# A change to a kernel

A Trainium2 kernel in Tile. Each change is traced through the code before it is run; then its result is given, and at the end why.

## The inputs

From the reference program:

~~~python
D_MODEL = 1024
BATCH = 1
SEQ = 256
DEPTH = 2
CTX_LEN = 256
GRID_W = 64
HEAD_DIM = 64
NA_HEADS = 6
NA_WIN_H = 8
NA_WIN_W = 16
NA_QBLK_W = 16
NA_KBLK_W = NA_QBLK_W + NA_WIN_W
SW_HEADS = 6
SW_KV_HEADS = 2
SW_WINDOW = 128
SW_BLOCK = 128
CONV_DIM = 256
CONV_WIDTH = 31
D_FF = 2816
ROPE_BASE = 10000.0
EPS = 1e-6
NEG_INF = -1e30
N_BRANCH = 3
N_MOD = 9
A_DIM = NA_HEADS * HEAD_DIM
B_Q_DIM = SW_HEADS * HEAD_DIM
B_KV_DIM = SW_KV_HEADS * HEAD_DIM
IN_DIM = 3 * A_DIM + B_Q_DIM + 2 * B_KV_DIM + 2 * CONV_DIM + N_BRANCH * D_MODEL
SPLIT_POINTS = (A_DIM, 2 * A_DIM, 3 * A_DIM, 3 * A_DIM + B_Q_DIM,
                3 * A_DIM + B_Q_DIM + B_KV_DIM, 3 * A_DIM + B_Q_DIM + 2 * B_KV_DIM,
                3 * A_DIM + B_Q_DIM + 2 * B_KV_DIM + 2 * CONV_DIM)
kernel_name = 'hybrid_natten_swa_conformer_prefix_dit_block'
_drawn_inputs = setup_inputs
def setup_inputs(seed: int = 0) -> dict:
    key = jax.random.key(seed)
    ks = jax.random.split(key, 32)
    f32 = jnp.float32
    D = D_MODEL
    nrm = lambda k, shape, fan_in: jax.random.normal(k, shape, f32) * fan_in ** -0.5
    small = lambda k, shape, s: jax.random.normal(k, shape, f32) * s
    return {
        'x': jax.random.normal(ks[0], (BATCH, SEQ, D), f32),
        'c': jax.random.normal(ks[1], (BATCH, D), f32),
        'ctx': jax.random.normal(ks[2], (BATCH, CTX_LEN, D), f32),
        'c_ctx': jax.random.normal(ks[3], (D,), f32),
        'w_ada': nrm(ks[4], (DEPTH, D, N_MOD * D), D),
        'b_ada': small(ks[5], (DEPTH, N_MOD * D), 0.02),
        'norm_g': 1.0 + small(ks[6], (DEPTH, 3, D), 0.05),
        'w_ffn1_gu': nrm(ks[7], (DEPTH, D, 2 * D_FF), D),
        'w_ffn1_down': nrm(ks[8], (DEPTH, D_FF, D), D_FF),
        'w_ffn2_gu': nrm(ks[9], (DEPTH, D, 2 * D_FF), D),
        'w_ffn2_down': nrm(ks[10], (DEPTH, D_FF, D), D_FF),
        'w_in': nrm(ks[11], (DEPTH, D, IN_DIM), D),
        'b_gate': small(ks[12], (DEPTH, N_BRANCH * D), 0.02),
        'na_rpb': small(ks[13], (DEPTH, NA_HEADS, 2 * NA_WIN_H - 1, 2 * NA_WIN_W - 1), 0.1),
        'sw_sink': small(ks[14], (DEPTH, SW_HEADS), 0.5),
        'conv_dw_w': nrm(ks[15], (DEPTH, CONV_WIDTH, CONV_DIM), CONV_WIDTH),
        'conv_dw_b': small(ks[16], (DEPTH, CONV_DIM), 0.02),
        'conv_ln_g': 1.0 + small(ks[17], (DEPTH, CONV_DIM), 0.05),
        'conv_ln_b': small(ks[18], (DEPTH, CONV_DIM), 0.02),
        'w_out_a': nrm(ks[19], (DEPTH, A_DIM, D), A_DIM),
        'w_out_b': nrm(ks[20], (DEPTH, B_Q_DIM, D), B_Q_DIM),
        'w_out_c': nrm(ks[21], (DEPTH, CONV_DIM, D), CONV_DIM),
        'w_out': nrm(ks[22], (DEPTH, D, D), D),
        'final_g': 1.0 + small(ks[23], (D,), 0.05),
    }
def setup_inputs(seed=0):
    import zlib
    import numpy as np
    out = dict(_drawn_inputs(seed))
    spreads = {}
    factors = {'b_gate': 8.0,
     'na_rpb': 8.0,
     'sw_sink': 8.0,
     'conv_dw_b': 7.482,
     'conv_ln_g': 3.814,
     'conv_ln_b': 8.0}
    for name, (base, spread) in spreads.items():
        noise = np.random.default_rng([zlib.crc32(name.encode()), seed]).standard_normal(out[name].shape)
        drawn = base * np.exp(spread * noise) if base else spread * noise
        out[name] = __import__('jax').numpy.asarray(drawn.astype(out[name].dtype))
    for name, factor in factors.items():
        out[name] = (out[name] * factor).astype(out[name].dtype)
    return out
~~~

## The kernel

This version passes the check below. Parts that the changes do not touch are left out, as marked.

~~~python
from collections import deque
from contextlib import ExitStack
from itertools import cycle
import numpy as np
import concourse.bass as bass
import concourse.tile as tile
from concourse import mybir
from concourse._compat import with_exitstack
F32 = mybir.dt.float32
F32R = mybir.dt.float32r
AF = mybir.ActivationFunctionType
ALU = mybir.AluOpType
AX = mybir.AxisListType
P = 128
D = 1024
KD = 8
NX = 256
NT = 512
DEPTH = 2
DFF = 2816
KF = 22
GRID_W = 64
WIN_W = 16
HD = 64
CONV_W = 31
CPAD = CONV_W // 2
EPS = 1e-6
NEG = -1e30
NMOD = 9
MT = NMOD * KD
QSCALE = HD ** -0.5
QA, KA, VA, QB, KB, VB, U, GT = 0, 384, 768, 1152, 1536, 1664, 1792, 2304
QB_ORDER = (0, 3, 1, 4, 2, 5)
V_C = 0
V_BADA = V_C + 2 * KD
V_NG = V_BADA + DEPTH * MT
V_FG = V_NG + DEPTH * 3 * KD
V_BG = V_FG + KD
V_CW = V_BG + DEPTH * 24
V_CB = V_CW + DEPTH * 2 * CONV_W
V_LG = V_CB + DEPTH * 2
V_LB = V_LG + DEPTH * 2
V_SK = V_LB + DEPTH * 2
V_N = V_SK + DEPTH * 6
C_COS = 0
C_SIN = C_COS + NX
C_MSW = C_SIN + NX
C_N = C_MSW + 3 * NX
SEG = NX + 2 * CPAD
PH_N = C_N + 2 * 2 * SEG
NQ = NX + 2
WB, WS = 8, 4
W_AHEAD = 3
N_AFTER = 300
N_EARLY = 2
N_WT = DEPTH * (2 * (2 * KF * KD + KD * KF) + 42 * KD + KD * (3 + 3 + 2) + KD * KD)
ADA_W = (KF - 2) * 2 * KD + 6 * KF
ADA_END = (48, 88, 128)
N_ADA = DEPTH * MT - 16
N_SLOTS = 62
LOOKAHEAD = 1
N_TAP = 3
N_TB = 2
N_RAWP = 4
N_WLP = 7
N_WHP = 8
N_YF = 1
N_ROT = 2
N_PF = 4
N_PT = 8
N_POOL = 2
CV_V = (1, 1)
CV_RATE = ((1, 2), (2, 5))
N_FIRST = {0: 3, 1: 7, 2: 5}
@with_exitstack
def dit_block_kernel(ctx, tc, xT, vec, ident_d, const, crow, gfin, rpb, ws, ada0, adaT, out):
    nc = tc.nc
    cpool = ctx.enter_context(tc.tile_pool(name="cpool", bufs=1))
    rawp = ctx.enter_context(tc.tile_pool(name="rawp", bufs=N_RAWP))
    whp = ctx.enter_context(tc.tile_pool(name="whp", bufs=N_WHP))
    wlp = ctx.enter_context(tc.tile_pool(name="wlp", bufs=N_WLP))
    slots = ctx.enter_context(tc.tile_pool(name="slots", bufs=N_SLOTS))
    small = ctx.enter_context(tc.tile_pool(name="small", bufs=8))
    psum = ctx.enter_context(tc.tile_pool(name="psum", bufs=8, space=bass.MemoryType.PSUM))
    plan = []
    uid = [0]
    def nm(s):
        uid[0] += 1
        return f"{s}_{uid[0]}"
    def S(dt=F32, name="s"):
        return slots.tile([P, 2 * NQ], dt, tag="s", name=nm(name))
    def S2(name):
        return S(F32R, name + "h"), S(F32R, name + "l")
    def ring(n, dt, name):
        return cycle([S(dt, name) for _ in range(n)])
    def PS(name="ps"):
        return psum.tile([P, NT], F32, tag="ps", name=nm(name))
    def f32(ap):
        return ap.bitcast(F32)
    def split(hi, lo, src):
        nc.scalar.activation(out=hi, in_=src, func=AF.Copy)
        nc.vector.tensor_tensor(out=lo, in0=src, in1=f32(hi), op=ALU.subtract)
    hx, hc = slice(0, NX), slice(NX, NT)
    half = (hx, hc)
    vt = cpool.tile([P, V_N], F32, name="vt")
    nc.scalar.dma_start(vt, vec)
    R = [cpool.tile([P, NT], F32, name=f"R{k}") for k in range(KD)]
    for k in range(KD):
        nc.sync.dma_start(R[k], xT[:, k, :])
    ident = cpool.tile([P, P], F32, name="ident")
    nc.scalar.dma_start(ident, ident_d)
    ones = cpool.tile([P, P], F32, name="ones")
    nc.vector.memset(ones, 1.0)
    onesC = cpool.tile([P, P], F32, name="onesC")
    nc.vector.memset(onesC, 1.0 / 256)
    oneD = cpool.tile([P, 1], F32, name="oneD")
    nc.vector.memset(oneD, 1.0 / D)
    eps = cpool.tile([P, 1], F32, name="eps")
    nc.vector.memset(eps, EPS)
    pick = cpool.tile([4, 2], F32, name="pick")
    nc.vector.tensor_tensor(out=pick, in0=ident[:4, 0:2], in1=ident[:4, 2:4], op=ALU.add)
    spare = cpool.tile([P, 1], F32, name="spare")
    junk = cpool.tile([P, NT], F32, name="junk")
    cs = S(name="cs")[:, :KD * 32].rearrange("p (k s) -> p k s", s=32)
    nc.gpsimd.memset(cs, 0.0)
    nc.scalar.activation(
        out=cs[:, :, 0:2], in_=vt[:, V_C:V_C + 2 * KD].rearrange("p (k s) -> p k s", s=2), func=AF.Silu
    )
    def phase():
        return cpool.tile([P, PH_N], F32, tag="phase", name=nm("phase"))
    mod, modA, modG = [], [], []
    for l in range(DEPTH):
        mod.append(cpool.tile([P, MT, 2], F32, name=f"mod{l}"))
        modA.append(cpool.tile([P, 3, KD, 2], F32, name=f"modA{l}"))
        modG.append(cpool.tile([P, 3, KD, 2], F32, name=f"modG{l}"))
    def shift(l, br, k, s):
        return mod[l][:, 3 * br * KD + k, s:s + 1]
    def mod_chunk(l, ch, ks=slice(0, KD)):
        br, what = divmod(ch, 3)
        n = ks.stop - ks.start
        src = mod[l][:, ch * KD + ks.start:ch * KD + ks.stop, :]
        if what == 1:
            tmp = small.tile([P, KD, 2], F32, tag="modt", name=nm("modt"), bufs=2)
            nc.vector.tensor_scalar(out=tmp[:, :n], in0=src, scalar1=1.0, scalar2=None, op0=ALU.add)
            o = V_NG + (l * 3 + br) * KD
            nc.vector.tensor_tensor(
                out=modA[l][:, br, ks], in0=tmp[:, :n],
                in1=vt[:, o + ks.start:o + ks.stop].unsqueeze(2).to_broadcast([P, n, 2]), op=ALU.mult,
            )
        elif what == 2:
            nc.vector.tensor_scalar(
                out=modG[l][:, br], in0=src, scalar1=0.5, scalar2=None, op0=ALU.mult
            )
    def ada_load(ch, h):
        raws = [S(name="araw") for _ in range(KD)]
        for k in range(KD):
            nc.sync.dma_start(raws[k][:, :NT], ada0[ch, h, k])
        return raws
    def ada_first(ch, raws):
        for h in range(2):
            pa = PS("ada")
            for k in range(KD):
                raw = raws[h][k]
                for j in range(4):
                    nc.tensor.matmul(
                        pa[32 * j:32 * j + 32, :P], cs[:, k, :], raw[:, j * P:(j + 1) * P],
                        start=(k == 0), stop=(k == KD - 1),
                    )
                if k < KD - 1:
                    yield
            sa = S(name="adas")
            nc.vector.tensor_copy(sa[:, :P], pa[:, :P])
            pt = PS("adat")
            nc.tensor.transpose(pt[:, :P], sa[:, :P], ident)
            ks = slice(4 * h, 4 * h + 4)
            o = V_BADA + ch * KD
            nc.vector.tensor_tensor(
                out=mod[0][:, ch * KD + ks.start:ch * KD + ks.stop, :],
                in0=pt[:, :P].rearrange("p (j q) -> p j q", q=32)[:, :, 0:2],
                in1=vt[:, o + ks.start:o + ks.stop].unsqueeze(2).to_broadcast([P, 4, 2]), op=ALU.add,
            )
            mod_chunk(0, ch, ks)
            yield
    class Ada:
        def __init__(self):
            self.n = 0
            self.rows = None
        def enter(self, late):
            self.rows = phase()[:, :2 * D].rearrange("p (s k) -> p s k", s=2)
            nc.vector.tensor_copy(self.rows[:, 0, 0:1], late)
            nc.gpsimd.dma_start(self.rows, crow.unsqueeze(0).to_broadcast([P, 2, D]))
            nc.scalar.activation(out=self.rows, in_=self.rows, func=AF.Silu)
        def run(self, n):
            for _ in range(n):
                l, t = divmod(self.n + 16, MT)
                if t % KD == 0:
                    self.acc = small.tile([P, KD, 2, 2], F32, tag="macc", name=nm("macc"), bufs=2)
                raw = rawp.tile([P, D], F32, tag="raw", name=nm("araw"))
                nc.sync.dma_start(raw, adaT[self.n])
                for s in range(2):
                    for h in range(2):
                        c = slice(h * NT, (h + 1) * NT)
                        nc.vector.tensor_tensor_reduce(
                            out=junk, in0=raw[:, c], in1=self.rows[:, s, c], scale=1.0, scalar=0.0,
                            op0=ALU.mult, op1=ALU.add, accum_out=self.acc[:, t % KD, s, h:h + 1],
                        )
                self.n += 1
                if t % KD == KD - 1:
                    c = slice(t + 1 - KD, t + 1)
                    m = mod[l][:, c, :]
                    nc.vector.tensor_tensor(out=m, in0=self.acc[..., 0], in1=self.acc[..., 1], op=ALU.add)
                    o = V_BADA + l * MT
                    nc.vector.tensor_tensor(
                        out=m, in0=m, in1=vt[:, o + c.start:o + c.stop].unsqueeze(2).to_broadcast([P, KD, 2]),
                        op=ALU.add,
                    )
                    mod_chunk(l, t // KD)
    ada = Ada()
    class Stream:
        def __init__(self):
            self.pos = 0
            self.made = 0
            self.ahead = 0
            self.blks = deque()
            self.raws = deque()
            self.loaded = 0
        def load(self):
            raw = rawp.tile([P, WB * P], F32, tag="raw", name=nm("raw"))
            nc.sync.dma_start(raw, ws[self.loaded])
            self.raws.append(raw)
            self.loaded += 1
        def make(self):
            o = self.made % WB * P
            if o == 0:
                if not self.raws:
                    self.load()
                self.raw = self.raws.popleft()
            hi = whp.tile([P, WS * P], F32R, tag="wh", name=nm("wh"))
            lo = wlp.tile([P, WS * P], F32R, tag="wl", name=nm("wl"))
            split(hi, lo, self.raw[:, o:o + WS * P])
            self.made += WS
            self.blks.append((hi, lo))
        def one(self, name, l, r, c):
            i = self.pos
            self.pos += 1
            plan.append((name, l, r, c))
            if i % WS == 0:
                if i:
                    self.blks.popleft()
                while self.made < min(i + (1 + self.ahead) * WS, N_WT):
                    self.make()
            o = (i % WS) * P
            return self.blks[0][0][:, o:o + P], self.blks[0][1][:, o:o + P]
        def col(self, name, l, c, n=KD):
            return [self.one(name, l, k * P, c) for k in range(n)]
        def wide(self, name, l, r, cs):
            o = (self.pos % WS) * P
            for c in cs:
                self.one(name, l, r, c)
            n = len(cs)
            return self.blks[0][0][:, o:o + n * P], self.blks[0][1][:, o:o + n * P]
    W = Stream()
    def mm3(ps, w, x, start, stop):
        (wh, wl), (xh, xl) = w, x
        nc.tensor.matmul(ps, wh, xh, start=start, stop=False)
        nc.tensor.matmul(ps, wh, xl, start=False, stop=False)
        nc.tensor.matmul(ps, wl, xh, start=False, stop=stop)
    def steps(ps, wts, xs, sl):
        n = len(wts)
        for k in range(n):
            mm3(ps[:, sl], wts[k], (xs[k][0][:, sl], xs[k][1][:, sl]), k == 0, k == n - 1)
            yield
    def gemm(*a):
        for _ in steps(*a):
            pass
    def inv_root(groups, nt, unit):
        pt = PS("sums")
        for t in range(nt):
            for i, g in enumerate(groups):
                nc.tensor.matmul(
                    pt[:, t:t + 1], g[:, t * P:(t + 1) * P], unit, start=i == 0, stop=i == len(groups) - 1
                )
        sd = small.tile([P, 4], F32, tag="sd", name=nm("sd"), bufs=2)
        nc.scalar.activation(out=sd[:, :nt], in_=pt[:, :nt], func=AF.Sqrt, bias=eps)
        nc.vector.reciprocal(out=sd[:, :nt], in_=sd[:, :nt])
        return sd
    def inv_rms(groups, nq, unit, out, new=S):
        nt = nq // P
        sd = inv_root(groups, nt, unit)
        dg = new(name="diag")
        for t in range(nt):
            nc.vector.tensor_scalar(
                out=dg[:, t * P:(t + 1) * P], in0=ident, scalar1=sd[:, t:t + 1], scalar2=None, op0=ALU.mult
            )
        yield
        pb = PS("rstd")
        nc.tensor.matmul(pb[:, :nq], ones, dg[:, :nq], start=True, stop=True)
        rs = new(name="rs")
        nc.scalar.activation(out=rs[:, :nq], in_=pb[:, :nq], func=AF.Copy)
        out.append(rs)
    class Norm:
        def __init__(self, l, br, sets):
            self.l, self.br, self.sets = l, br, sets
            self.nq = NX * len(sets)
            self.n_first = N_FIRST[len(sets)]
            self.Q = [None] * KD
            self.sq = None
            self.rs = None
            self.H = None
        def square(self, k, eng=None):
            full = slice(0, self.nq)
            sq = S(name="sq")
            nc.scalar.activation(out=sq[:, full], in_=R[k][:, full], func=AF.Square)
            if k == 0:
                self.sq = sq
                return
            if eng is None:
                eng = nc.vector if k == KD - 1 else nc.gpsimd
            a = self.sq
            eng.tensor_tensor(out=a[:, full], in0=a[:, full], in1=sq[:, full], op=ALU.add)
        def scale(self, k):
            l, br, n = self.l, self.br, len(self.sets)
            qh, ql = S2("q")
            for s in self.sets:
                A = modA[l][:, br, k, s:s + 1]
                q = slice(NQ * s, NQ * s + NX)
                nc.scalar.activation(out=qh[:, q], in_=R[k][:, half[s]], func=AF.Identity, scale=A)
                nc.vector.scalar_tensor_tensor(
                    out=ql[:, q], in0=R[k][:, half[s]], scalar=A, in1=f32(qh[:, q]),
                    op0=ALU.mult, op1=ALU.subtract,
                )
            b = mod[l][:, 3 * br * KD + k, :n].unsqueeze(2).to_broadcast([P, n, 2])
            bh, bl = (t.rearrange("p (s c) -> p s c", c=NQ)[:, :n, NX:] for t in (qh, ql))
            nc.scalar.activation(out=bh, in_=b, func=AF.Copy)
            nc.vector.tensor_tensor(out=bl, in0=b, in1=f32(bh), op=ALU.subtract)
            self.Q[k] = (qh, ql)
        def tile(self, k):
            self.square(k)
            self.scale(k)
        def first(self, fns, n):
            wts = [f() for f in fns[:n]]
            pss = [[PS("f") for _ in self.sets] for _ in wts]
            gen, res = None, []
            at = (2, 3) if len(self.sets) == 2 else (3, 6)
            for k in range(KD):
                if k == at[0]:
                    gen = inv_rms([self.sq], self.nq, oneD, res)
                if k in at:
                    next(gen, None)
                for i, w in enumerate(wts):
                    for s in self.sets:
                        self.on_q(pss[i][s], w, k, s)
            self.rs = res[0]
            self.H = []
            self.hidden(range(4))
            out = [self.parts(p) for p in pss]
            self.hidden(range(4, KD))
            for f in fns[n:]:
                w = f()
                p = [PS("f") for _ in self.sets]
                for k in range(KD):
                    for s in self.sets:
                        self.on_q(p[s], w, k, s)
                out.append(self.parts(p))
            return out
        def on_q(self, ps, w, k, s):
            q = slice(NQ * s, NQ * (s + 1))
            mm3(ps[:, :NQ], w[k], (self.Q[k][0][:, q], self.Q[k][1][:, q]), k == 0, k == KD - 1)
        def parts(self, p):
            out = []
            t = S(name="fs")
            for s in self.sets:
                b = small.tile([P, 1], F32, tag="fb", name=nm("fb"), bufs=16)
                nc.vector.tensor_copy(b, p[s][:, NX:NX + 1])
                sl = half[s]
                nc.vector.tensor_tensor(out=t[:, sl], in0=p[s][:, :NX], in1=self.rs[:, sl], op=ALU.mult)
                out.append((t[:, sl], sl, b))
            return out
        def hidden(self, ks):
            l, br = self.l, self.br
            full = slice(0, self.nq)
            for k in ks:
                h, lo = S2("H")
                t = S(name="nt")
                self.H.append((h, lo))
                if k >= KD - N_POOL:
                    nc.gpsimd.tensor_tensor(out=t[:, full], in0=R[k][:, full], in1=self.rs[:, full], op=ALU.mult)
                    for s in self.sets:
                        nc.scalar.activation(
                            out=t[:, half[s]], in_=t[:, half[s]], func=AF.Identity,
                            bias=shift(l, br, k, s), scale=modA[l][:, br, k, s:s + 1],
                        )
                    split(h[:, full], lo[:, full], t[:, full])
                    continue
                for s in self.sets:
                    sl = half[s]
                    nc.vector.scalar_tensor_tensor(
                        out=t[:, sl], in0=R[k][:, sl], scalar=modA[l][:, br, k, s:s + 1], in1=self.rs[:, sl],
                        op0=ALU.mult, op1=ALU.mult,
                    )
                for s in self.sets:
                    sl, B = half[s], shift(l, br, k, s)
                    nc.scalar.activation(out=h[:, sl], in_=t[:, sl], func=AF.Identity, bias=B)
                    nc.vector.scalar_tensor_tensor(
                        out=lo[:, sl], in0=t[:, sl], scalar=B, in1=f32(h[:, sl]), op0=ALU.add, op1=ALU.subtract,
                    )
    def traced():
        return len(nc.cur_bb.bb.instructions)
    def in_order(begin, end, n):
        prev = {}
        for j, i in enumerate(list(nc.cur_bb.bb.instructions)[begin:end + n], begin):
            if i.engine in prev:
                tc.add_manual_dep(i, prev[i.engine], mybir.DependencyInfo(
                    mybir.DependencyClass.NoSync, mybir.DependencyReason.DATA), reason="in_order")
            if j < end:
                prev[i.engine] = i.name
    class FirstNorm(Norm):
        def scale(self, k):
            qh, ql = S2("q")
            for s in self.sets:
                A, sl = modA[0][:, 0, k, s:s + 1], half[s]
                nc.scalar.activation(out=qh[:, sl], in_=R[k][:, sl], func=AF.Identity, scale=A)
                nc.vector.scalar_tensor_tensor(
                    out=ql[:, sl], in0=R[k][:, sl], scalar=A, in1=f32(qh[:, sl]),
                    op0=ALU.mult, op1=ALU.subtract,
                )
            self.Q[k] = (qh, ql)
        def first(self, fns, n):
            self.begin = traced()
            return self.blocks(fns)
        def done(self):
            in_order(self.begin, self.end, N_AFTER)
        def blocks(self, fns):
            wts, pss, gens, res = [], [], [], []
            def block():
                wts.append(fns[len(wts)]())
                pss.append(PS("f"))
                gens.append(steps(pss[-1], wts[-1], self.Q, slice(0, NT)))
            def go(gen, n=1):
                for _ in range(n):
                    next(gen, None)
            raws = [ada_load(1, 0)]
            for k in range(KD):
                self.square(k, nc.vector)
            W.load()
            W.load()
            raws.append(ada_load(1, 1))
            chunk = ada_first(1, raws)
            go(chunk, 2)
            norm = inv_rms([self.sq], self.nq, oneD, res)
            go(norm)
            go(chunk, 6)
            for k in range(4):
                if k % 2 == 0:
                    W.make()
                self.scale(k)
            block()
            for k in range(4):
                go(chunk)
                go(gens[0])
            block()
            for k in range(4):
                go(chunk)
                go(gens[1])
            zero = [ada_load(0, 0)]
            W.load()
            zero.append(ada_load(0, 1))
            zero = ada_first(0, zero)
            for k in range(4, KD):
                self.scale(k)
                go(zero)
            go(norm)
            self.rs = res[0]
            self.H = []
            for gen in gens:
                for _ in range(4):
                    go(zero)
                    go(gen)
                go(gen)
            block()
            self.hidden(range(4))
            for _ in gens[-1]:
                go(zero)
            go(zero, KD)
            b = mod[0][:, :KD, :]
            bb = cpool.tile([P, KD, 4], F32R, name="bb")
            split(bb[:, :, 0:2], bb[:, :, 2:4], b)
            pb = PS("fb")
            n = len(wts)
            for i, w in enumerate(wts):
                for k in range(KD):
                    for j in range(2):
                        nc.tensor.matmul(
                            pb[:4, i * P:(i + 1) * P], bb[:, k, :], w[k][j],
                            start=k == 0 and j == 0, stop=k == KD - 1 and j == 1)
            br = S(name="br")
            nc.vector.tensor_copy(br[:4, :n * P], pb[:4, :n * P])
            for _ in range(N_EARLY):
                W.make()
            self.end = traced()
            self.hidden(range(4, KD))
            pc = PS("fc")
            for i in range(n):
                nc.tensor.matmul(pc[:, 2 * i:2 * i + 2], br[:4, i * P:(i + 1) * P], pick, start=True, stop=True)
            sb = small.tile([P, 2 * n], F32, tag="sb", name=nm("sb"), bufs=1)
            nc.vector.tensor_copy(sb, pc[:, :2 * n])
            out = []
            for i, ps in enumerate(pss):
                t = S(name="fs")
                nc.vector.tensor_tensor(out=t[:, :NT], in0=ps, in1=self.rs[:, :NT], op=ALU.mult)
                out.append([(t[:, half[s]], half[s], sb[:, 2 * i + s:2 * i + s + 1]) for s in self.sets])
            return out
    def residual(l, br, f, ps, sets):
        for s in sets:
            nc.vector.scalar_tensor_tensor(
                out=R[f][:, half[s]], in0=ps[:, half[s]], scalar=modG[l][:, br, f, s:s + 1], in1=R[f][:, half[s]],
                op0=ALU.mult, op1=ALU.add,
            )
    def project(l, br, name, xs, sets, nxt, bg=lambda f: 0):
        for f in range(KD):
            ps = PS("pr")
            gemm(ps, W.col(name, l, f * P, len(xs)), xs, slice(0, NX * len(sets)))
            residual(l, br, f, ps, sets)
            nxt(f)
            if f == KD - 2:
                nc.scalar.activation(out=spare, in_=R[f][:, 0:1], func=AF.Sqrt, bias=eps, scale=0.0)
            ada.run(bg(f))
    def ffn(l, br, norm, nxt, ada_end=None):
        name = "w_ffn1" if br == 0 else "w_ffn2"
        sets = norm.sets
        full = slice(0, NX * len(sets))
        cols = [c for i in range(KF) for c in (i * P, DFF + i * P)]
        nf = norm.n_first
        todo = cols[nf:]
        pend = norm.first([lambda c=c: W.col(name + "_gu", l, c) for c in cols[:nf]], 3)
        if ada_end:
            ada.enter(mod[l][:, 3 * br * KD, 0:1])
        n0 = ada.n
        def bg(i):
            if not ada_end or i < 2:
                return 0
            at = min(i - 1, KF - 2) * 2 * KD + max(i + 1 - KF, 0) * KF
            return n0 + (ada_end - n0) * min(at, ADA_W) // ADA_W - ada.n
        G = []
        for i in range(KF):
            while len(pend) < 2:
                ps = PS("g")
                gemm(ps, W.col(name + "_gu", l, todo.pop(0)), norm.H, full)
                pend.append([(ps[:, full], full, None)])
            a, b = pend.pop(0), pend.pop(0)
            gh, gl = S2("g")
            g = S(name="g")
            if len(a) < len(b):
                ps, sl, _ = a[0]
                a = [(ps[:, half[s]], half[s], None) for s in sets]
            if len(b) < len(a):
                ps, sl, _ = b[0]
                b = [(ps[:, half[s]], half[s], None) for s in sets]
            for pa, pb in zip(a, b):
                sl = pa[1]
                if pa[2] is None:
                    nc.scalar.activation(out=g[:, sl], in_=pa[0], func=AF.Silu)
                else:
                    t, _, bias = pa
                    nc.scalar.activation(out=g[:, sl], in_=t, func=AF.Silu, bias=bias)
                if pb[2] is None:
                    nc.vector.tensor_tensor(out=g[:, sl], in0=pb[0], in1=g[:, sl], op=ALU.mult)
                else:
                    t, _, bias = pb
                    nc.vector.scalar_tensor_tensor(
                        out=g[:, sl], in0=t, scalar=bias, in1=g[:, sl], op0=ALU.add, op1=ALU.mult)
            split(gh[:, full], gl[:, full], g[:, full])
            G.append((gh, gl))
            ada.run(bg(i))
        if isinstance(norm, FirstNorm):
            norm.done()
        project(l, br, name + "_down", G, sets, nxt, lambda f: bg(KF + f))
    def middle(l, norm, nxt):
        last = l == DEPTH - 1
        full = slice(0, NT)
        qs = hx if last else full
        nst = 1 if last else 2
        sets = [0] if last else [0, 1]
        nu = 2 if last else 3
        def pair(name):
            if not last:
                return S2(name)
            t = S(F32R, name)
            return t[:, hx], t[:, hc]
# ... lines 590 to 596 left out
        def w_in(c):
            return W.col("w_in", l, c)
        cols = [KA + j * P for j in range(3)] + [U + 256, U]
        fb = norm.first([lambda c=c: w_in(c) for c in cols], 3)
        rows = (slice(0, HD), slice(HD, P))
        ka = []
        for parts in fb[:3]:
            kh, kl = S2("ka")
            for t, sl, b in parts:
                nc.scalar.activation(out=kh[:, sl], in_=t, func=AF.Identity, bias=b)
                nc.vector.scalar_tensor_tensor(
                    out=kl[:, sl], in0=t, scalar=b, in1=f32(kh[:, sl]), op0=ALU.add, op1=ALU.subtract)
            ka.append((kh, kl))
        sg = S(name="sg")
        for s, (pg, pu) in enumerate(zip(fb[3][:nst], fb[4])):
            t, sl, b = pg
            nc.vector.tensor_scalar(out=b, in0=b, scalar1=0.5, scalar2=None, op0=ALU.mult)
            nc.scalar.activation(out=sg[:, sl], in_=t, func=AF.Tanh, bias=b, scale=0.5)
            nc.gpsimd.tensor_scalar(
                out=sg[:, sl], in0=sg[:, sl], scalar1=1.0, scalar2=1.0, op0=ALU.mult, op1=ALU.add)
# ... lines 617 to 619 left out
        H = norm.H
        def block(c, sl):
            ps = PS("b")
            for _ in steps(ps, w_in(c), H, sl):
                yield
            return ps
        def now(gen):
            while True:
                try:
                    next(gen)
                except StopIteration as e:
                    return e.value
        pg = now(block(U + 256 + P, qs))
        sg = S(name="sg")
        nc.scalar.activation(out=sg[:, qs], in_=pg[:, qs], func=AF.Tanh, scale=0.5)
        pu = now(block(U + P, qs))
        nc.vector.scalar_tensor_tensor(
            out=hp[:, 1, :nst, CPAD:CPAD + NX],
# ... lines 638 to 641 left out
        def after(n, fn):
            due.append([n * (2 if last else 1), fn])
        def tick(n=1):
            for d in due:
                d[0] -= n
            while due and due[0][0] <= 0:
                due.pop(0)[1]()
        def flush():
            while due:
                due.pop(0)[1]()
        yc = []
        def conv():
            accs = [S(name="cacc") for _ in range(2)]
            cw = small.tile([P, 2 * CONV_W], F32, tag="cw", name=nm("cw"), bufs=1)
            o = V_CW + l * 2 * CONV_W
            nc.vector.tensor_scalar(
                out=cw, in0=vt[:, o:o + 2 * CONV_W], scalar1=0.5, scalar2=None, op0=ALU.mult)
            def wide(t):
                return t[:, qs].rearrange("p (s t) -> p s t", t=NX)
            for j in range(CONV_W):
                for c in range(2):
                    acc, o = accs[c], c * CONV_W + j
                    x, w = hp[:, c, :nst, j:j + NX], cw[:, o:o + 1]
                    if j == 0:
                        ob = V_CB + l * 2 + c
                        nc.vector.tensor_scalar(
                            out=wide(acc), in0=x, scalar1=w, scalar2=vt[:, ob:ob + 1], op0=ALU.mult, op1=ALU.add)
                    else:
                        nc.vector.scalar_tensor_tensor(
                            out=wide(acc), in0=x, scalar=w, in1=wide(acc), op0=ALU.mult, op1=ALU.add)
                    yield
            taps = ring(N_TAP, F32, "ctap")
            sq, res = [], []
            gen = []
            def new(name):
                return next(taps)
            def mean():
                pm = PS("cmean")
                for c in range(2):
                    nc.tensor.matmul(pm[:, qs], onesC, accs[c][:, qs], start=c == 0, stop=c == 1)
                for c in range(2):
                    nc.vector.tensor_tensor(out=accs[c][:, qs], in0=accs[c][:, qs], in1=pm[:, qs], op=ALU.subtract)
                    q = new("csq")
                    nc.scalar.activation(out=q[:, qs], in_=accs[c][:, qs], func=AF.Square)
                    sq.append(q)
                after(14, sums)
            def sums():
                gen.append(inv_rms(sq, qs.stop, onesC[:, 0:1], res, new))
                next(gen[0])
                after(14, rest)
            def rest():
                next(gen[0], None)
                for c in range(2):
                    t = accs[c]
                    og, ob = V_LG + l * 2 + c, V_LB + l * 2 + c
                    nc.vector.scalar_tensor_tensor(
                        out=t[:, qs], in0=t[:, qs], scalar=vt[:, og:og + 1], in1=res[0][:, qs],
                        op0=ALU.mult, op1=ALU.mult,
                    )
                    nc.gpsimd.tensor_scalar(
                        out=t[:, qs], in0=t[:, qs], scalar1=1.0, scalar2=vt[:, ob:ob + 1], op0=ALU.mult, op1=ALU.add)
                    g = new("cg")
                    nc.scalar.activation(out=g[:, qs], in_=t[:, qs], func=AF.Tanh, scale=0.5)
                    nc.vector.scalar_tensor_tensor(
                        out=t[:, qs], in0=g[:, qs], scalar=1.0, in1=t[:, qs], op0=ALU.add, op1=ALU.mult)
                    h, lo = pair("yc")
                    nc.scalar.activation(out=h[:, qs], in_=t[:, qs], func=AF.Copy, scale=0.5)
                    nc.vector.scalar_tensor_tensor(
                        out=lo[:, qs], in0=t[:, qs], scalar=0.5, in1=f32(h[:, qs]), op0=ALU.mult, op1=ALU.subtract)
                    yc.append((h, lo))
            after(10, mean)
        cv = conv()
        def run(gen, n):
            for _ in range(n):
                if next(gen, "end") == "end":
                    return
# ... lines 718 to 724 left out
        V = [[S(F32R, "v") for _ in range(2)] for _ in range(4)]
# ... lines 726 to 730 left out
        def query(j):
            ps = yield from block(QA + j * P, qs)
            qh, ql = pair("q")
            nc.scalar.activation(out=qh[:, qs], in_=ps[:, qs], func=AF.Copy, scale=-QSCALE)
            nc.vector.scalar_tensor_tensor(
                out=ql[:, qs], in0=ps[:, qs], scalar=-QSCALE, in1=f32(qh[:, qs]),
                op0=ALU.mult, op1=ALU.subtract)
            qa.append((qh, ql))
        def rope(ps, scale, sl):
            z, t = next(rots), next(rots)
            nc.scalar.activation(out=z[:, sl], in_=ps[:, sl], func=AF.Copy, scale=scale)
            for i in range(4):
                r, o = slice(i * 32, (i + 1) * 32), slice((i ^ 1) * 32, ((i ^ 1) + 1) * 32)
                nc.vector.scalar_tensor_tensor(
                    out=t[r, hx], in0=ps[o, hx], scalar=scale, in1=sinT[r], op0=ALU.mult, op1=ALU.mult)
            nc.gpsimd.tensor_tensor(out=z[:, hx], in0=z[:, hx], in1=cosT, op=ALU.mult)
            nc.gpsimd.tensor_tensor(out=z[:, hx], in0=z[:, hx], in1=t[:, hx], op=ALU.add)
            return z
        def key_b():
            ps = yield from block(KB, full)
            z = rope(ps, 1.0, full)
            kh, kl = S2("kb")
            split(kh[:, full], kl[:, full], z[:, full])
            kb.append((kh, kl))
        def query_b(j):
            ps = PS("qb")
            yield from steps(ps, [W.one("w_in_qb", l, k * P, j) for k in range(KD)], H, qs)
            z = rope(ps, -QSCALE, qs)
            qh, ql = pair("qx")
            split(qh[:, qs], ql[:, qs], z[:, qs])
            qb.append((qh, ql))
        M = [None] * KD
        gates, halves = {}, []
        def gate(b, f):
            pg = yield from block(GT + b * D + f * P, qs)
            if halves:
                g = halves.pop()
            else:
                t = S(name="gate")
                g = t[:, qs]
                if last:
                    halves.append(t[:, hc])
            o = b * KD + f
            nc.scalar.activation(out=g, in_=pg[:, qs], func=AF.Tanh, bias=hb[:, o:o + 1], scale=0.5)
            gates[b, f] = g
# ... lines 776 to 803 left out
        hb = small.tile([P, 24], F32, tag="hb", name=nm("hb"), bufs=2)
        o = V_BG + l * 24
        nc.vector.tensor_scalar(out=hb, in0=vt[:, o:o + 24], scalar1=0.5, scalar2=None, op0=ALU.mult)
        nsink = small.tile([P, 6], F32, tag="nsink", name=nm("nsink"), bufs=2)
        o = V_SK + l * 6
        nc.vector.tensor_scalar(out=nsink, in0=vt[:, o:o + 6], scalar1=-1.0, scalar2=None, op0=ALU.mult)
        class Pair:
            def __init__(self, kind, j):
                self.kind, self.j = kind, j
                self.tb = None
                self.pf = {}
                self.p = [{} for _ in range(2)]
            def bias(self):
                if self.kind or self.tb is not None:
                    return
                self.tb = []
                for s in range(2):
                    t = next(tbs)
                    v = t[:, :6 * GRID_W]
                    nc.scalar.dma_start(v, rpb[l, 2 * self.j + s])
                    nc.scalar.activation(out=v, in_=v, func=AF.Copy, scale=-1.0)
                    self.tb.append(t)
# ... lines 826 to 838 left out
            def soft(self, u, pss):
                self.pf[u] = [self.soft_one(u, s, ps) for s, ps in enumerate(pss)]
            def soft_one(self, u, s, ps):
                pf = next(pfs)
                st = small.tile([P, 8], F32, tag="st", name=nm("st"))
# ... lines 844 to 921 left out
        npv = [0]
        def chain(*gens):
            for g in gens:
                yield from g
        ahead = {b: [(b, f) for f in range(KD)] for b in range(3)}
        def some(b, n):
            out, ahead[b][:n] = ahead[b][:n], []
            return [gate(*bf) for bf in out]
# ... lines 930 to 939 left out
        def taps(n):
            a, b = CV_RATE[l]
            if n * a % b < a:
                run(cv, 1)
        def step(n):
            nonlocal done
            for _ in range(n):
                done += 1
                if next(fill, "end") == "end":
                    flush()
                    return
                taps(done)
                tick()
        us = [(h, u) for h in (Pair(kind, j) for kind in range(2) for j in range(3)) for u in range(nu)]
        us[0][0].bias()
        for n, _ in enumerate(chain(query(0), query(1))):
            taps(n)
        LA = LOOKAHEAD
        N = len(us)
        W.ahead = W_AHEAD
# ... lines 960 to 981 left out
        W.ahead = 0
# ... lines 983 to 987 left out
    def held(fn, k):
        if put_off:
            f, j = put_off.pop()
            f(j)
        if fn:
            put_off.append((fn, k))
    both = [0, 1]
    norm = FirstNorm(0, 0, both)
    norm.n_first = N_FIRST[0]
# ... lines 997 to 1000 left out
        norm, nxt = nxt, Norm(l, 2, [0] if last else both)
        middle(l, norm, nxt.tile)
        norm = nxt
# ... lines 1004 to 1013 left out
            def final(k):
                nxt.square(k)
                pt = PS("fin")
                for t in range(2):
                    nc.tensor.transpose(pt[:, t * P:(t + 1) * P], R[k][:, t * P:(t + 1) * P], ident)
                for t in range(2):
                    h, c = divmod(k * P, NT)
                    nc.vector.tensor_tensor(
                        out=fin[t][h][:, c:c + P], in0=pt[:, t * P:(t + 1) * P],
                        in1=gf[:, k * P:(k + 1) * P], op=ALU.mult)
            ffn(l, 2, norm, lambda k: held(final, k))
            held(None, None)
    sd = inv_root([nxt.sq], 2, oneD)
# ... lines 1027 to 1036 left out
def feature_tiles(v):
    v = np.asarray(v)
    return np.ascontiguousarray(v.reshape(-1, P).T)
# ... lines 1040 to 1059 left out
    xT = np.ascontiguousarray(tok.T.reshape(KD, P, NT).transpose(1, 0, 2))
    cc = np.stack([a["c"][0], a["c_ctx"]], axis=-1)
    cvec = np.ascontiguousarray(cc.reshape(KD, P, 2).transpose(1, 0, 2)).reshape(P, 2 * KD)
    cw = a["conv_dw_w"].reshape(DEPTH, CONV_W, 2, P).transpose(3, 0, 2, 1).reshape(P, -1)
    sink = np.broadcast_to(a["sw_sink"].reshape(1, -1), (P, DEPTH * 6))
    vec = np.concatenate(
        [cvec, feature_tiles(a["b_ada"]), feature_tiles(a["norm_g"]), feature_tiles(a["final_g"]),
         feature_tiles(a["b_gate"]), cw, feature_tiles(a["conv_dw_b"]), feature_tiles(a["conv_ln_g"]),
         feature_tiles(a["conv_ln_b"]), sink], axis=1)
# ... lines 1069 to 1099 left out
SHAPES = {
# ... lines 1101 to 1103 left out
def program(nc):
    args = [nc.dram_tensor(f"in_{n}_dram", s, F32, kind="ExternalInput").ap() for n, s in SHAPES.items()]
    out = nc.dram_tensor("out_0_dram", (NX, D), F32, kind="ExternalOutput").ap()
    with tile.TileContext(nc) as tc:
        return dit_block_kernel(tc, *args, out)
def kernel(**inputs):
    import concourse.bacc as bacc
    from concourse.bass_utils import run_bass_kernel_spmd
    nc = bacc.Bacc("TRN2", target_bir_lowering=False, num_devices=1)
    plan = program(nc)
    arrays = {f"in_{k}_dram": v for k, v in pack(inputs, plan).items()}
    r = run_bass_kernel_spmd(nc, [arrays], core_ids=[0])
    return r.results[0]["out_0_dram"].reshape(1, NX, D)
~~~

## The check

Each version is built for the chip and then run in the instruction-level simulator with its race detector on. The run must end, and the outputs must be finite and agree with the reference within bounds. A version can fail by a data race, a semaphore race, a deadlock, NaN or inf, wrong values, a read of memory that it has not written, or a refusal by the build. The simulator fills memory that was never written with NaN and refuses most reads of bytes that still belong to an earlier tile. Tile gives a tile its slot at its first write; tiles of one tag take their slots in the order in which the code first writes them, while other ready work may be reordered; a deadlock over slots is found when the kernel is built.

## Change 1, to the kernel above

~~~diff
--- before.py
+++ after.py
@@ -71,7 +71,7 @@
 N_POOL = 2
 CV_V = (1, 1)
 CV_RATE = ((1, 2), (2, 5))
-N_FIRST = {0: 3, 1: 7, 2: 5}
+N_FIRST = {0: 4, 1: 7, 2: 5}
 @with_exitstack
 def dit_block_kernel(ctx, tc, xT, vec, ident_d, const, crow, gfin, rpb, ws, ada0, adaT, out):
     nc = tc.nc
@@ -103,10 +103,9 @@
     hx, hc = slice(0, NX), slice(NX, NT)
     half = (hx, hc)
     vt = cpool.tile([P, V_N], F32, name="vt")
-    nc.scalar.dma_start(vt, vec)
+    nc.scalar.dma_start(vt[:, :V_BADA], vec[:, :V_BADA])
+    nc.scalar.dma_start(vt[:, V_BADA:], vec[:, V_BADA:])
     R = [cpool.tile([P, NT], F32, name=f"R{k}") for k in range(KD)]
-    for k in range(KD):
-        nc.sync.dma_start(R[k], xT[:, k, :])
     ident = cpool.tile([P, P], F32, name="ident")
     nc.scalar.dma_start(ident, ident_d)
     ones = cpool.tile([P, P], F32, name="ones")
@@ -121,6 +120,7 @@
     nc.vector.tensor_tensor(out=pick, in0=ident[:4, 0:2], in1=ident[:4, 2:4], op=ALU.add)
     spare = cpool.tile([P, 1], F32, name="spare")
     junk = cpool.tile([P, NT], F32, name="junk")
+    nc.scalar.activation(out=spare, in_=oneD, func=AF.Silu)
     cs = S(name="cs")[:, :KD * 32].rearrange("p (k s) -> p k s", s=32)
     nc.gpsimd.memset(cs, 0.0)
     nc.scalar.activation(
@@ -376,14 +376,23 @@
                 nc.vector.tensor_tensor(out=t[:, sl], in0=p[s][:, :NX], in1=self.rs[:, sl], op=ALU.mult)
                 out.append((t[:, sl], sl, b))
             return out
-        def hidden(self, ks):
+        def normed(self, k):
+            t = S(name="nt")
+            for s in self.sets:
+                sl = half[s]
+                nc.vector.scalar_tensor_tensor(
+                    out=t[:, sl], in0=R[k][:, sl], scalar=modA[self.l][:, self.br, k, s:s + 1], in1=self.rs[:, sl],
+                    op0=ALU.mult, op1=ALU.mult,
+                )
+            return t
+        def hidden(self, ks, nts=None):
             l, br = self.l, self.br
             full = slice(0, self.nq)
             for k in ks:
                 h, lo = S2("H")
-                t = S(name="nt")
                 self.H.append((h, lo))
                 if k >= KD - N_POOL:
+                    t = S(name="nt")
                     nc.gpsimd.tensor_tensor(out=t[:, full], in0=R[k][:, full], in1=self.rs[:, full], op=ALU.mult)
                     for s in self.sets:
                         nc.scalar.activation(
@@ -392,12 +401,7 @@
                         )
                     split(h[:, full], lo[:, full], t[:, full])
                     continue
-                for s in self.sets:
-                    sl = half[s]
-                    nc.vector.scalar_tensor_tensor(
-                        out=t[:, sl], in0=R[k][:, sl], scalar=modA[l][:, br, k, s:s + 1], in1=self.rs[:, sl],
-                        op0=ALU.mult, op1=ALU.mult,
-                    )
+                t = nts[k] if nts else self.normed(k)
                 for s in self.sets:
                     sl, B = half[s], shift(l, br, k, s)
                     nc.scalar.activation(out=h[:, sl], in_=t[:, sl], func=AF.Identity, bias=B)
@@ -439,66 +443,74 @@
             def go(gen, n=1):
                 for _ in range(n):
                     next(gen, None)
+            def load_x(ks):
+                for k in ks:
+                    nc.sync.dma_start(R[k], xT[:, k, :])
             raws = [ada_load(1, 0)]
-            for k in range(KD):
-                self.square(k, nc.vector)
+            W.load()
+            load_x(range(4))
+            W.load()
+            load_x(range(4, KD))
             W.load()
             W.load()
             raws.append(ada_load(1, 1))
             chunk = ada_first(1, raws)
-            go(chunk, 2)
-            norm = inv_rms([self.sq], self.nq, oneD, res)
-            go(norm)
-            go(chunk, 6)
-            for k in range(4):
-                if k % 2 == 0:
-                    W.make()
+            go(chunk, KD)
+            zero = [ada_load(0, 0), ada_load(0, 1)]
+            W.load()
+            zero = ada_first(0, zero)
+            self.scale(0)
+            block()
+            go(gens[0])
+            for k in range(1, 4):
                 self.scale(k)
-            block()
-            for k in range(4):
-                go(chunk)
                 go(gens[0])
             block()
+            go(gens[1], 4)
             for k in range(4):
-                go(chunk)
-                go(gens[1])
-            zero = [ada_load(0, 0)]
-            W.load()
-            zero.append(ada_load(0, 1))
-            zero = ada_first(0, zero)
+                self.square(k, nc.vector)
+            block()
+            go(gens[2], 4)
+            for k in range(4, KD):
+                self.square(k, nc.vector)
+            block()
+            go(gens[3], 4)
+            norm = inv_rms([self.sq], self.nq, oneD, res)
+            go(chunk, KD)
             for k in range(4, KD):
                 self.scale(k)
-                go(zero)
+                go(gens[0])
+            go(norm)
+            go(gens[1], 4)
             go(norm)
             self.rs = res[0]
-            self.H = []
-            for gen in gens:
-                for _ in range(4):
-                    go(zero)
-                    go(gen)
-                go(gen)
-            block()
-            self.hidden(range(4))
-            for _ in gens[-1]:
-                go(zero)
+            go(gens[2], 4)
+            nts = [self.normed(k) for k in range(KD - N_POOL)]
             go(zero, KD)
+            go(gens[3], 4)
             b = mod[0][:, :KD, :]
             bb = cpool.tile([P, KD, 4], F32R, name="bb")
-            split(bb[:, :, 0:2], bb[:, :, 2:4], b)
             pb = PS("fb")
             n = len(wts)
-            for i, w in enumerate(wts):
-                for k in range(KD):
-                    for j in range(2):
-                        nc.tensor.matmul(
-                            pb[:4, i * P:(i + 1) * P], bb[:, k, :], w[k][j],
-                            start=k == 0 and j == 0, stop=k == KD - 1 and j == 1)
+            self.H = []
+            for h in range(2):
+                ks = slice(4 * h, 4 * h + 4)
+                split(bb[:, ks, 0:2], bb[:, ks, 2:4], b[:, ks])
+                self.hidden(range(4 * h, min(4 * h + 4, KD - N_POOL)), nts)
+                for k in range(ks.start, ks.stop):
+                    for i, w in enumerate(wts):
+                        for j in range(2):
+                            nc.tensor.matmul(
+                                pb[:4, i * P:(i + 1) * P], bb[:, k, :], w[k][j],
+                                start=k == 0 and j == 0, stop=k == KD - 1 and j == 1)
+                if h == 0:
+                    go(zero, KD)
             br = S(name="br")
             nc.vector.tensor_copy(br[:4, :n * P], pb[:4, :n * P])
             for _ in range(N_EARLY):
                 W.make()
             self.end = traced()
-            self.hidden(range(4, KD))
+            self.hidden(range(KD - N_POOL, KD))
             pc = PS("fc")
             for i in range(n):
                 nc.tensor.matmul(pc[:, 2 * i:2 * i + 2], br[:4, i * P:(i + 1) * P], pick, start=True, stop=True)
~~~

### Trace

1. The diff, in order.
 - `N_FIRST = {0: 4, ...}`: the first norm takes four column blocks, so `wts`, `pss` and `gens` reach length 4. This touches tags "wh", "wl" and "ps".
 - `vt` is filled by two DMAs split at `V_BADA`. The `R[k]` loads move into `blocks`.
 - `nc.scalar.activation(out=spare, in_=oneD, func=AF.Silu)` is added.
 - `hidden` is split: `normed(k)` makes "nt" tiles (tag "s"), and `hidden(ks, nts=None)` may take ready ones.
 - `blocks` is reordered: more `W.load()` early, no explicit `W.make()` before the blocks, four blocks, squares between them, `zero` loaded early.
 - The `bb`/`pb` part is split into two halves, with `k` outside `i`; `pb` is one PSUM bank.
 - The last `hidden` covers only `range(KD - N_POOL, KD)`, that is k = 6, 7.

2. `vt` and `spare`. The two DMAs cover columns 0..15 and 16..V_N-1, disjoint and together the whole tile. The reader of `vt[:, V_C:V_C + 2 * KD]` needs columns 0..15, which the first DMA writes. `oneD` is memset before the new activation. `spare` is [P, 1] in SBUF, and ScalarE may write it. The later Sqrt into `spare` is ordered by Tile's write-after-write tracking. Closed.

3. `R[k]`. Is any `R[k]` read before its load is traced? `load_x(range(4))` and `load_x(range(4, KD))` stand before `self.scale(0)` and before every `square`. All eight are therefore written before the first reader in the code. Closed by those two lines.

4. The modulation. `scale(0)` reads `modA[0][:, 0, 0, s]`, written by `mod_chunk(0, 1, ks)`. `ada_first` yields seven times per half for k = 0..6 and once after `mod_chunk`, so `go(chunk, KD)` completes h = 0 and covers k = 0..3. The second `go(chunk, KD)` completes h = 1 before `scale(4)`. For the shift, `go(zero, KD)` precedes the bb half 0 and another follows at `if h == 0`, so `b[:, 4:8]` is written before half 1. `hidden(range(0, 4), nts)` needs shifts 0..3 and `hidden(range(4, 6), nts)` needs 4 and 5. Closed.

5. `inv_rms` and `nts`. The first `go(norm)` gives `sd` and `diag`, the second gives `rs` and ends with `res[0]`. `normed(k)` comes after `self.rs = res[0]`. The list holds k = 0..5, and `hidden` indexes it only up to 5. Closed.

6. Raw ring of weights, `N_RAWP = 4`. Four `W.load()` calls fill raw 0..3. The fifth, after the two `ada_load(0, ...)`, needs raw 0 back. Raw 0 holds `WB` = 8 blocks and serves two `make` calls, those of the first `block()`. Those splits need only raw 0 and wh/wl tiles 0 and 1. None of them needs the fifth load or a later sync DMA, since the `R` and ada loads stand before it on sync. Closed.

7. Weight ring, with `self.ahead` = 0 here. `one` makes a tile when `i % WS == 0`, while `self.made < i + 4`. One `col` has positions i..i+7, so it makes two hi/lo pairs.
 - Block 0: i = 0 and 4, tiles 0, 1.
 - Block 1: i = 8 and 12, tiles 2, 3.
 - Block 2: i = 16 and 20, tiles 4, 5.
 - Block 3: i = 24 and 28, tiles 6, 7.

 That is eight "wh" and eight "wl" tiles. `N_WHP = 8`, `N_WLP = 7`. Can lo tile 7 get a slot when it is first written?

8. Last readers of the lo tiles. Popping `blks` frees nothing, because a release depends on all accessors. `wts` keeps the slices, and the matmul into `pb` reads `w[k][j]` for j = 0 and 1, and j = 1 is the lo tile. For lo tile 0 (block 0, k = 0..3) the last reader is the `pb` matmul at h = 0, k = 3, i = 0. Lo tiles 1, 3 and 5 are read in half h = 1. No lo tile of blocks 0..2 is free before the `pb` matmuls of half 0. Before the change three blocks made six lo tiles, and the two `N_EARLY` makes came after the `pb` matmuls, which fits in 7.

9. Can those `pb` matmuls run before lo tile 7 is written? They read `bb[:, k, :]`, whose columns 2:4 come from the VectorE subtract in `split(bb[:, ks, 0:2], bb[:, ks, 2:4], b[:, ks])`. Lo tile 7 is written by the VectorE subtract in `split(hi, lo, self.raw[...])` inside the fourth `block()`, earlier in the code. Left to a free scheduler, the later work might go first. But `first` sets `self.begin = traced()`, `self.end = traced()` stands after the `pb` matmuls, and `ffn` calls `norm.done()`, which runs `in_order(self.begin, self.end, N_AFTER)`. That gives each instruction in the range a dependency on the previous one of its engine.
 - VectorE: the write of lo tile 7 precedes the `bb` subtract.
 - TensorE: the k = 4..7 steps of `gens[3]`, which read lo tile 7, precede every `pb` matmul.

10. The cycle closes: lo tile 7 needs a slot; the first slot to come back is lo tile 0's (or 2's or 4's, in the same half); its release needs `pb` matmuls; these need the `bb` subtract; VectorE order puts that subtract behind the write of lo tile 7. The TensorE order closes a second cycle over the same slot. Neither depends on timing, and it is a slot deadlock that the build can find.

11. Remaining place: `pb` accumulation. Four groups share bank and quadrant 0 (`pb[:4, i * P:(i + 1) * P]`), now with `k` outside `i`, and `start` at k = 0, j = 0 for each i. The Trainium skill's PSUM page says that such a first matmul clears the written bits of the whole 2 KiB bank on the quadrants written. At k = 0, the start of i = 3 clears the bits of groups 0..2; at k = 1, j = 0 those groups overwrite instead of adding, so their k = 0 share is lost. This would be a fault in the bias of three blocks, had the program run.

12. PSUM space. Four `pss` tiles stay live, and ada, adat, sums/rstd and fb are short beside them, with 8 banks. In slots "s", about 16 araw of `zero`, 8 of `chunk`, 16 of Q, up to 8 squares and `cs` make 49 of 62 around the squares. Nothing there outranks step 10.

13. Weighing. Two faults are found: the missing eighth lo slot, certain on every schedule because of `in_order`, and the interleaved accumulation groups, which need a run to show. The slot cycle is met first, when the schedule is built. The forecast is a deadlock over the "wl" slots, with step 11's fault as what would lie behind it.

Verdict before the run: it deadlocks (chance of passing: 2 in 100).

### Result

The version deadlocked.

~~~text
DeadlockException: Deadlock detected!
Tile cw_2557_13820 (needed by I-13821, InstTensorScalarPtr from kernel.py::669) is waiting for a slot of tag 'cw' of pool 'small' (bufs=1); all of that tag's slots are held by cw_747_4011.
Tile raw_158_833 (needed by I-834, InstDMACopy from kernel.py::229) is waiting for a slot of tag 'raw' of pool 'rawp' (bufs=4); all of that tag's slots are held by araw_156_826, raw_13_141, raw_147_784, raw_42_232.
Tile wl_77_349 (needed by I-351, InstTensorTensor from kernel.py::102) is waiting for a slot of tag 'wl' of pool 'wlp' (bufs=7); all of that tag's slots are held by wl_46_241, wl_48_245, wl_57_280, wl_59_284, wl_66_312, wl_68_316, wl_75_345.
If the tiles on a line above must be live at the same time, raise bufs= for their tag or give some of them another tag.
  line 1125, in kernel: plan = program(nc)
  line 1119, in program: with tile.TileContext(nc) as tc:
~~~

## Trying a fix

Steps 7 to 10 found it: wl_77_349, refused in pool 'wlp' (bufs=7), is their lo tile 7; wl_46_241 to wl_75_345 are tiles 0 to 6. The repair gives tile 7 a slot of tag "s", and one start per bank mends step 11's fault.

~~~diff
--- before.py
+++ after.py
@@ -237,5 +237,8 @@
                 self.raw = self.raws.popleft()
             hi = whp.tile([P, WS * P], F32R, tag="wh", name=nm("wh"))
-            lo = wlp.tile([P, WS * P], F32R, tag="wl", name=nm("wl"))
+            if self.made == N_WLP * WS:
+                lo = S(F32R, "wl")[:, :WS * P]
+            else:
+                lo = wlp.tile([P, WS * P], F32R, tag="wl", name=nm("wl"))
             split(hi, lo, self.raw[:, o:o + WS * P])
             self.made += WS
@@ -503,5 +506,5 @@
                             nc.tensor.matmul(
                                 pb[:4, i * P:(i + 1) * P], bb[:, k, :], w[k][j],
-                                start=k == 0 and j == 0, stop=k == KD - 1 and j == 1)
+                                start=k == 0 and i == 0 and j == 0, stop=k == KD - 1 and j == 1)
                 if h == 0:
                     go(zero, KD)
~~~

Seven lo tiles stay in "wlp"; the eighth takes one "s" slot, where about 45 of 62 are in use, and no SBUF is added. The two early makes follow the `pb` matmuls that free "wl" slots. The single start clears the bank's bits, so the other three groups first overwrite, then add; `in_order` keeps that start first. A left-out line or a later slot wait remains the risk, which is small beside the closed cycle. Chance of passing: 82 in 100.

The patched version stopped with an error in the simulator.

~~~text
RuntimeError: I-689: start=False matmul into fb_105_552 outside an open accumulation group in that PSUM bank (none started, already stopped, or the data belongs to another group): missing start=True?
~~~

### A second try, on top of the first

The build's deadlock is gone: this run reached the simulator, where the first try's second edit fell short. I-689 is refused because it writes fb_105_552 with start=False outside an open group. Likely it is the k = 0, j = 0 matmul of i = 1: only i = 0 had start=True, so the columns of i = 1 to 3 never opened a group. A start for every i inside the `k` loop is no cure either, since each clears the written bits of the others. The change's loop order, `k` outside `i`, is the fault. A repair has to close each group before the next opens in that bank, while half 0 still runs before the second `go(zero, KD)`. So each half takes its own bank, `i` outside `k`, and `br` adds the two halves.

~~~diff
--- before.py
+++ after.py
@@ -494,5 +494,5 @@
             b = mod[0][:, :KD, :]
             bb = cpool.tile([P, KD, 4], F32R, name="bb")
-            pb = PS("fb")
+            br = S(name="br")
             n = len(wts)
             self.H = []
@@ -501,14 +501,17 @@
                 split(bb[:, ks, 0:2], bb[:, ks, 2:4], b[:, ks])
                 self.hidden(range(4 * h, min(4 * h + 4, KD - N_POOL)), nts)
-                for k in range(ks.start, ks.stop):
-                    for i, w in enumerate(wts):
+                pb = PS("fb")
+                for i, w in enumerate(wts):
+                    for k in range(ks.start, ks.stop):
                         for j in range(2):
                             nc.tensor.matmul(
                                 pb[:4, i * P:(i + 1) * P], bb[:, k, :], w[k][j],
-                                start=k == 0 and i == 0 and j == 0, stop=k == KD - 1 and j == 1)
+                                start=k == ks.start and j == 0, stop=k == ks.stop - 1 and j == 1)
                 if h == 0:
+                    nc.vector.tensor_copy(br[:4, :n * P], pb[:4, :n * P])
                     go(zero, KD)
-            br = S(name="br")
-            nc.vector.tensor_copy(br[:4, :n * P], pb[:4, :n * P])
+                else:
+                    nc.vector.tensor_tensor(
+                        out=br[:4, :n * P], in0=br[:4, :n * P], in1=pb[:4, :n * P], op=ALU.add)
             for _ in range(N_EARLY):
                 W.make()
~~~

Each group now runs its eight matmuls, four `k` by two `j`, from start to stop before the next `i` opens, so a later clear hits only finished sums. The copy into `br` empties the first bank before the second half's `PS("fb")`; with four `pss` tiles and the two of `zero`, at most seven of eight banks are live. `br` is held a little longer in "s", which has room. The left-out lines and values never yet compared remain the risk. Chance of passing: 88 in 100.

The patched version passed the check.

The run confirms that one "s" slot for lo tile 7 and closed groups, each half in its own `pb` tile, pass together; neither was run alone, and the patched version was not run on a chip. The patch cures both faults. It gives up `k` outside `i` and the single sum over both halves: the second half takes a further PSUM tile and an add into `br`. Try 2's reading of I-689 is false. Tiles and instructions share one counter, as wl_77_349 and I-351 show. Counted on from fb_105_552 through the printed code, the k = 0, j = 0 matmul of i = 1 is I-581, and I-689 is the k = 7, j = 0 matmul of i = 1. I-688, just before it, carries the stop of i = 0. So the simulator accepted the single start, which the Trainium skill's PSUM page allows for disjoint columns, and refused a matmul without a start after a stop in the bank. The fault of try 1 was its stops, not the loop order, and closing each group before the next opens is not shown to be the only repair. One start with one stop, on the last `pb` matmul, was not run.

## Why change 1 failed

Tile returns a slot after all accessors of its tile. When `in_order` puts those accessors behind the write that needs the slot, the ring must hold every tile live at that write. Three blocks made six lo tiles for seven slots before the change.

For the second fault, the rule is the Trainium skill's PSUM page: groups that share a bank and quadrant must not each clear the written bits while another is open. For matmuls called as in this kernel, the simulator also refuses one with start=False once a stop has closed the group in its bank and quadrant, until a new start has opened a group there. Before the change `i` stood outside `k`, so each group closed before the next opened.

On a chip. The build stops while the instructions are being ordered, so no program exists and nothing reaches a chip.

The trace in hindsight. Steps 7 to 10 decided the deadlock. Step 12 is false where it counts "16 of Q" and "49 of 62" around the squares. Only `scale(0)` to `scale(3)` have run there, so Q holds 8 tiles and the same sum gives 41. By that count the first try's "about 45" is also too high: at most 41 are in use before lo tile 7 takes its slot.

Step 11's clearing of open groups was never run as written: the build stopped first, and the first try had already changed the starts. Its refusal shows that the stop of i = 0 came while i = 1 to 3 still had matmuls to run, not the lost sums. In the patched version `i` is outside `k`, each half closes its groups in its own `pb`, and `br` adds the halves.

To carry over. When a change adds a block whose weight slices stay in use until a later matmul, count the ring tiles held until that last reader against `bufs`, and check whether a forced engine order puts the reader behind the next write to that ring. When a change swaps loops round an accumulation, check that no group is still open at the next start in its bank and quadrant, and, where groups share one start, that the stop stands only on the last matmul of them all.
